# A change to a kernel

A Trainium2 kernel in Tile. Each change is traced through the code before it is run; then its result is given, and at the end why.

## The inputs

From the reference program:

~~~python
D_MODEL = 1024
BATCH = 1
SEQ = 512
DEPTH = 1
CTX_LEN = 256
GRID_W = 64
EPS = 1e-6
HG_HEADS = 4
HG_DK = 128
HG_DV = 128
HG_KDIM = HG_HEADS * HG_DK
HG_WIDTH = HG_HEADS * HG_DV
CHUNK = 32
HY_WIDTH = 512
HY_SHORT = 3
HY_EMB = 33
HY_FILTER_HIDDEN = 64
HY_FILTER_SCALE = 0.05
HY_DECAY_TARGET = 1e-2
HY_FAST_PCT = 0.3
HY_SLOW_PCT = 1.5
SPLIT_POINTS = (HG_KDIM, 2 * HG_KDIM, 3 * HG_KDIM, 3 * HG_KDIM + HG_WIDTH,
                3 * HG_KDIM + 2 * HG_WIDTH, 3 * HG_KDIM + 2 * HG_WIDTH + 3 * HY_WIDTH)
IN_WIDTH = 3 * HG_KDIM + 2 * HG_WIDTH + 3 * HY_WIDTH + 2 * D_MODEL
N_GROUPS = 4
EXPERTS_PER_GROUP = 8
TOP_K = 2
D_EXPERT = 512
kernel_name = "hybrid_hgrn2_hyena_hmoe_dit_block"
F32 = jnp.float32
~~~

The reference program's inputs, by name, type and shape:

~~~text
x: float32 [1, 512, 1024]
c: float32 [1, 1024]
ctx: float32 [1, 256, 1024]
c_ctx: float32 [1024]
ada_w: float32 [1, 1024, 6144]
ada_b: float32 [1, 6144]
norm1_g: float32 [1, 1024]
norm2_g: float32 [1, 1024]
w_in: float32 [1, 1024, 6144]
hgrn_lb: float32 [2, 2, 512]
hgrn_norm_g: float32 [1, 128]
hy_conv_w: float32 [1, 3, 1536]
hy_conv_b: float32 [1, 1536]
hy_filt_w1: float32 [1, 33, 64]
hy_filt_b1: float32 [1, 64]
hy_filt_freq1: float32 [1, 64]
hy_filt_w2: float32 [1, 64, 64]
hy_filt_b2: float32 [1, 64]
hy_filt_freq2: float32 [1, 64]
hy_filt_w3: float32 [1, 64, 1024]
hy_d: float32 [1, 512]
w_proj_a: float32 [1, 512, 1024]
w_proj_b: float32 [1, 512, 1024]
w_out: float32 [1, 1024, 1024]
moe_router_g_w: float32 [1, 1024, 4]
moe_router_g_b: float32 [1, 4]
moe_router_e_w: float32 [1, 4, 1024, 8]
moe_router_e_b: float32 [1, 4, 8]
moe_w_gate: float32 [1, 4, 8, 1024, 512]
moe_w_up: float32 [1, 4, 8, 1024, 512]
moe_w_down: float32 [1, 4, 8, 512, 1024]
final_norm_g: float32 [1024]
~~~

## The kernel

This version passes the check below. Parts that the changes do not touch are left out, as marked.

~~~python
import math
from contextlib import ExitStack
import concourse.bass as bass
import concourse.tile as tile
from concourse import mybir
from concourse.bass import ds
from concourse._compat import with_exitstack
F32 = mybir.dt.float32
F32R = mybir.dt.float32r
BF = mybir.dt.bfloat16
I32 = mybir.dt.int32
AF = mybir.ActivationFunctionType
OP = mybir.AluOpType
AX = mybir.AxisListType
P = 128
T = 512
NT = 4
TC = 256
D = 1024
KD = 8
H = 4
EPS = 1e-6
NE = 32
CAP = 64
NEXTRA = 15
NA = 19
NB = 23
NJ = 14
NU = 3
N8 = 10
FIX = 4
W1 = 8
# ... lines 33 to 35 left out
ORD = (5, 3, 2, 7, 6, 0, 4, 1)
LEAD = 2
BIG = 16
LAG = 4
ADA = 2
NV = 5
NW = 12
LK = (4, 2)
PN = ()
K0 = 12
K1 = 0
PLAN = (26, 28, 36, 38, 44, 54, 57, 62, 76, 80, 84, 94, 112)
TWO_PI_HI = 6.28125
TWO_PI_LO = 2.0 * math.pi - 6.28125
MAGIC = 12582912.0
C_ID, C_MF, C_MD, C_ONE, C_TRI, C_TOK, C_WT, C_I32, C_HALF, C_N = 0, 128, 256, 288, 416, 544, 548, 580, 612, 614
@with_exitstack
def kernel_body(ctx: ExitStack, tc: tile.TileContext, a, out, dbg=None):
    nc = tc.nc
    V, G = nc.vector, nc.gpsimd
    dbg = dbg or {}
    PSUM = bass.MemoryType.PSUM
    NOSYNC = mybir.DependencyInfo(mybir.DependencyClass.NoSync, mybir.DependencyReason.DATA)
    def dump(name, tile_ap, idx=None):
        if name in dbg:
            dst = dbg[name] if idx is None else dbg[name][idx]
            nc.sync.dma_start(dst, tile_ap)
    const = ctx.enter_context(tc.tile_pool(name="const", bufs=1))
    dram = ctx.enter_context(tc.tile_pool(name="dram", bufs=1, space=bass.MemoryType.DRAM))
    pp = ctx.enter_context(tc.tile_pool(name="pp", bufs=1, space=PSUM))
    base = ctx.enter_context(tc.tile_pool(name="base", bufs=1))
    mid = ctx.enter_context(tc.tile_pool(name="mid", bufs=1))
    front = ExitStack()
    fp = front.enter_context(tc.tile_pool(name="front", bufs=1))
    def ps_mm(shape=(P, 512)):
        return pp.tile(list(shape), F32, name="ps_mm", tag="mm", bufs=4)
    def ps_t(shape=(P, 512)):
        return pp.tile(list(shape), F32, name="ps_t", tag="t", bufs=4)
    def th(name, shape=(P, 512), dt=F32):
        return fp.tile(list(shape), dt, name=name, tag="h", bufs=NB)
    def tj(name, shape=(P, 512), dt=F32):
        return fp.tile(list(shape), dt, name=name, tag="j", bufs=NJ)
    def ts(name, shape=(P, 512), dt=F32):
        return fp.tile(list(shape), dt, name=name, tag="s", bufs=3)
    def ta(name, shape=(P, 2, 512), dt=F32):
        return mid.tile(list(shape), dt, name=name, tag="a", bufs=NA)
    def unit(name, shape, dt=F32):
        return base.tile(list(shape), dt, name=name, tag="w8", bufs=NU)
    gate, users = [None], []
    def act(o, i, f, **kw):
        r = nc.scalar.activation(o, i, f, **kw)
        if f not in (AF.Copy, AF.Identity, AF.Square):
            users.append(r)
            if gate[0] is not None:
                tc.add_manual_dep(r.ins, gate[0].ins.name, NOSYNC, reason="activation table")
        return r
    def act_set(name):
        p = nc.scalar.preload_act_table_set(name)
        for r in users:
            tc.add_manual_dep(p.ins, r.ins.name, NOSYNC, reason="activation table")
        users.clear()
        gate[0] = p
    EXPLN, SIGM, SILU = "natural_log_exp_and_others", "sigmoid_and_others", "silu_and_others"
    def mm(o, l, r, start=True, stop=True):
        nc.tensor.matmul(o, l, r, start=start, stop=stop)
    def mm3(o, l, r, start, stop):
        mm(o, l[1], r[0], start, False)
        mm(o, l[0], r[1], False, False)
        mm(o, l[0], r[0], False, stop)
    def split(view, shape):
        hi = fp.tile(list(shape), F32R, name="wh", tag="wh", bufs=2)
        lo = fp.tile(list(shape), F32R, name="wl", tag="wl", bufs=2)
        act(hi, view, AF.Copy)
        V.tensor_sub(lo, view, hi)
        return hi, lo
    def later(r):
        return tc.keep_in_program_order(r)
    cst = const.tile([P, C_N], F32, name="cst")
# ... lines 114 to 118 left out
    cT = const.tile([P, 2, KD], F32, name="cT")
# ... lines 120 to 128 left out
    eps_t = const.tile([P, 1], F32, name="eps_t")
# ... lines 130 to 146 left out
    zero = const.tile([P, 512], BF, name="zero")
    V.memset(zero, 0.0)
    def warm(n):
        p = ps_t()
        for i in range(n):
            mm(p, zero[:, 0:P], zero)
    V.tensor_copy(fw[0:33, 0, 64:P], fw[0:33, 0, 0:64])
    V.tensor_copy(fw[0:64, 1, 64:P], fw[0:64, 1, 0:64])
    pf = const.tile([P, 4], F32, name="pf")
    prm = const.tile([P, P], F32, name="prm", tag="prm")
    def cw(w, n):
        return prm[:, w * 12 + n:w * 12 + n + 1]
    def cb(n):
        return prm[:, 36 + n:37 + n]
    def hyd(n):
        return prm[:, 48 + n:49 + n]
    ng = prm[:, 68:69]
    xs_d = dram.tile([T, D], F32, name="xs_d")
    mrow_d = dram.tile([4, D], F32, name="mrow_d")
    ada_v = a["ada_w"][0].rearrange("(p k) n -> p k n", k=KD)
    w_in_v = a["w_in"][0].rearrange("(k p) n -> p k n", p=P)
    def columns2(c0, c1):
        w = unit("wi", (P, 2, KD, P))
        nc.sync.dma_start(w[:, 0], w_in_v[:, :, c0:c0 + P])
        nc.sync.dma_start(w[:, 1], w_in_v[:, :, c1:c1 + P])
        return w[:, 0], w[:, 1]
    def columns(c0):
        w = unit("wi", (P, KD, 256))
        nc.sync.dma_start(w, w_in_v[:, :, c0:c0 + 256])
        return w[:, :, 0:P], w[:, :, P:2 * P]
# ... lines 177 to 188 left out
    for k in range(KD):
        if k == NU:
            for m in range(4):
                nc.sync.dma_start(tabf[m], a["k_tabf"][:, m])
        aws.append(unit("aw", (P, 2048)))
        nc.sync.dma_start(aws[k], ada_v[:, k, 0:2048])
    firsts = columns2(2560, 3072)
    pada = ps_mm()
    def ada_row(k):
        for j in range(4):
            mm(pada[32 * j:32 * j + 32], ccs[:, k, :], aws[k][:, j * 512:(j + 1) * 512], k == 0, k == KD - 1)
    order = ExitStack()
    order.enter_context(tc.manual_schedule(engines={mybir.EngineType.PE, mybir.EngineType.DVE}))
    warm(W1)
    pz = ps_t()
    mm(pz, fw[0:33, 0], zT[0:33])
# ... lines 205 to 208 left out
    ccs = const.tile([P, KD, 32], F32, name="ccs")
    V.memset(ccs, 0.0)
    act_set(SILU)
    for j in range(2):
        act(ccs[:, :, j], cT[:, j, :], AF.Silu)
    def sin_layer(ps, b, f, nm):
        x = tj(nm + "a")
        V.tensor_scalar(x, ps, pf[:, b:b + 1], pf[:, f:f + 1], op0=OP.add, op1=OP.mult)
        n = tj(nm + "n")
        V.tensor_scalar(n, x, 1.0 / (2.0 * math.pi), MAGIC, op0=OP.mult, op1=OP.add)
        V.tensor_scalar(n, n, MAGIC, None, op0=OP.subtract)
        V.scalar_tensor_tensor(x, n, -TWO_PI_HI, x, op0=OP.mult, op1=OP.add)
        V.scalar_tensor_tensor(x, n, -TWO_PI_LO, x, op0=OP.mult, op1=OP.add)
        V.tensor_scalar(x, x, 3.1415925, -3.1415925, op0=OP.min, op1=OP.max)
        s = tj(nm + "s")
        act(s, x, AF.Sin)
        return s
# ... lines 226 to 233 left out
    h2f = sin_layer(pz, 2, 3, "f2")
    warm(W3)
    act_set(EXPLN)
    def rstd_of(x, nm, junk, n=D):
        ss = const.tile([P, 1], F32, name=nm + "s", tag="st", bufs=8)
        act(junk, x, AF.Square, accum_out=ss)
        act(ss, ss, AF.Ln, scale=1.0 / n, bias=eps_t)
        r = const.tile([P, 1], F32, name=nm + "r", tag="st", bufs=8)
        act(r, ss, AF.Exp, scale=-0.5)
        return r
    hp, hm, xn = [], [], []
    def filters(m):
        for j, (dst, nm) in enumerate(((hp, "hp"), (hm, "hm"))):
            ph = ps_t()
            mm(ph, h2f[:, m * P:(m + 1) * P], w3[:, j])
            x = tj(f"{nm}{m}")
            V.tensor_mul(x, ph, dec[m])
            dst.append(x)
    def normed(i):
        r = rstd_of(xts[i], "x", th("junk", (P, D), BF))
        xn.append(ta("xn", (P, D)))
        V.tensor_scalar(xn[i], xts[i], r, None, op0=OP.mult)
    def dft_steps(b, srcs_c, srcs_s, new, r, hold=False):
        for cs, src in ((0, srcs_c), (2, srcs_s)):
            p2 = []
            for par in range(2):
                p = ps_mm() if hold and cs and not par else ps_t()
                for aa in range(2):
                    mm(p, tabf[cs + par][:, aa, b * P:(b + 1) * P], src[par * 2 + aa], aa == 0, aa == 1)
                p2.append(p)
                if par == 0:
# ... lines 265 to 277 left out
    def dft(b, srcs_c, srcs_s, new):
        r = []
        for _ in dft_steps(b, srcs_c, srcs_s, new, r):
            pass
        return r
    def new_a():
        t = ta("spec")
        return t[:, 0], t[:, 1]
# ... lines 286 to 313 left out
    VLO = (0, 2, 4, 6)
    def turned(k, pool):
        p = pool()
        for i in range(NT):
            nc.tensor.transpose(p[:, i * P:(i + 1) * P], xn[i][:, k * P:(k + 1) * P], ident)
        return p
# ... lines 320 to 328 left out
    gc = const.tile([P, 2, KD], F32, name="gc", tag="gc")
    sc = const.tile([P, 2, KD], F32, name="sc")
    def by_k(x):
        return x.rearrange("p (j k) -> p k j", k=4)
    def shift_scale(j):
        V.tensor_add(by_k(sc[:, j]), pc[:, :, 0, :, j], by_k(prm[:, 81:89]))
        V.tensor_add(by_k(gc[:, j]), pc[:, :, 1, :, j], by_k(prm[:, 89:97]))
        V.scalar_tensor_tensor(gc[:, j], gc[:, j], 1.0, prm[:, 73:81], op0=OP.add, op1=OP.mult)
# ... lines 337 to 340 left out
    ws = [[fp.tile([P, KD, P], F32R, name=n, tag=n, bufs=2) for n in ("wh", "wl")] for w in firsts]
    pair = [ps_mm() for w in ws]
    def high(j):
        act(ws[j][0], firsts[j], AF.Copy)
    def low(j, eng):
        eng.tensor_sub(ws[j][1], firsts[j], ws[j][0])
    def partial(j, k):
        hi, lo = ws[j]
        mm3(pair[j], (hi[:, k], lo[:, k]), (hT[k][:, 0], hT[k][:, 1]), k == 0, k == KD - 1)
    raw = []
    def ready(k):
        if k + 5 < KD:
            pre.append(turned(k + 5, (ps_t, ps_mm, ps_t)[k]))
        raw.append(ts("hraw"))
        g, s = gc[:, 0, k:k + 1], sc[:, 0, k:k + 1]
        V.tensor_scalar(raw[k], pre[k], g, s, op0=OP.mult, op1=OP.add)
        hT.append(ta("hT", dt=F32R))
        act(hT[k][:, 0], pre[k], AF.Identity, scale=g, bias=s)
    def rest(k):
        (V if k in VLO else G).tensor_sub(hT[k][:, 1], raw[k], hT[k][:, 0])
# ... lines 361 to 380 left out
    def parts_of(w):
        return split(w, (P, KD, P))
    def times_x(w):
        p = ps_mm()
        for k in range(KD):
            mm3(p, (w[0][:, k], w[1][:, k]), (hT[k][:, 0], hT[k][:, 1]), k == 0, k == KD - 1)
        return p
    def times_ctx(w):
        q = ps_mm((P, TC))
        for k in range(KD):
            mm3(q, (w[0][:, k], w[1][:, k]), (hcT[k // 2][:, k % 2, 0], hcT[k // 2][:, k % 2, 1]), k == 0, k == KD - 1)
        return q
    def proj(w):
        return times_x(parts_of(w))
    def conv3(u, p, n):
        act(u, p, AF.Identity, scale=cw(1, n), bias=cb(n))
        V.scalar_tensor_tensor(u[:, 1:T], p[:, 0:T - 1], cw(0, n), u[:, 1:T], op0=OP.mult, op1=OP.add)
        V.scalar_tensor_tensor(u[:, 0:T - 1], p[:, 1:T], cw(2, n), u[:, 0:T - 1], op0=OP.mult, op1=OP.add)
# ... lines 399 to 423 left out
    def weights():
        for j in range(1, 4):
            yield from columns2(2560 + P * j, 3072 + P * j)
        for j in range(0, 4, 2):
            yield from columns(3584 + P * j)
        for h in range(4):
            yield from columns2(512 + P * h, 1024 + P * h)
            yield from columns2(1536 + P * h, P * h)
        for c in range(2):
            yield from columns(2048 + 256 * c)
# ... lines 434 to 438 left out
    def evac(n, p):
        if n < 8:
            j = n // 2
            if n % 2 == 0:
                conv3(u[j], p, j)
            else:
                x1 = tj("x1")
                conv3(x1, p, 4 + j)
                G.tensor_mul(u[j], u[j], x1)
        else:
            conv3(x0[n - 8], p, n)
    wsrc = weights()
    seq = [parts_of(next(wsrc))]
    evac(0, pair[0])
    ncx = norm_ctx()
    last = pair[1]
    def advance(n):
        nonlocal last
        p = times_x(seq.pop(0))
        seq.append(parts_of(next(wsrc)))
        evac(n - 1, last)
        last = p
# ... lines 461 to 465 left out
    last = times_x(seq.pop(0))
    seq.append(parts_of(next(wsrc)))
    ut = []
    for m in range(4):
# ... lines 470 to 479 left out
    Y = []
# ... lines 481 to 503 left out
    def new_j():
        return tj("dx"), tj("dy")
    seq.append(parts_of(next(wsrc)))
    r0 = dft(0, ut, ut, new_j)
    y0 = product(0, r0)
    evac(8, last)
    next(y0)
    last = times_x(seq.pop(0))
    seq.append(parts_of(next(wsrc)))
    next(y0)
    r1 = dft(1, ut, ut, new_j)
# ... lines 515 to 517 left out
    last = times_x(seq.pop(0))
    seq.append(parts_of(next(wsrc)))
    next(y1)
    evac(10, last)
    last = times_x(seq.pop(0))
    seq.append(parts_of(next(wsrc)))
    next(y1)
    next(y1)
    evac(11, last)
    Z, ZC, VB, VC, Q, S = {}, {}, {}, {}, {}, {}
    def gate_of(h, d, w):
        p, q = times_x(w), times_ctx(w)
        if d == 0:
            ZC[h] = tj("zc", (P, 2, TC))
        Z[d, h] = tj("z")
        act(Z[d, h], p, AF.Copy)
        V.tensor_copy(ZC[h][:, d], q)
    gate_of(0, 0, seq.pop(0))
    yb = []
    for j in range(4):
# ... lines 538 to 553 left out
        yb.append((hl[:, 0], hl[:, 1]))
    seq.append(parts_of(next(wsrc)))
    gate_of(0, 1, seq.pop(0))
    order.close()
    order.enter_context(tc.manual_schedule(engines={mybir.EngineType.PE}))
    seq.append(parts_of(next(wsrc)))
    lbc = const.tile([P, 3, 8], F32, name="lbc")
    mx = const.tile([P, 8], F32, name="lbm")
    V.tensor_max(mx, prm[:, 52:60], prm[:, 60:68])
    e01 = const.tile([P, 2, 8], F32, name="lbe")
# ... lines 564 to 570 left out
    def lb(d, h):
        return lbc[:, 0, d * 4 + h:d * 4 + h + 1]
    def oml(d, h):
        return lbc[:, 1, d * 4 + h:d * 4 + h + 1]
    smask = fp.tile([P, T + 32], F32, name="smask")
# ... lines 576 to 578 left out
    def steps_x(w, p):
        for k in range(KD):
            mm3(p, (w[0][:, k], w[1][:, k]), (hT[k][:, 0], hT[k][:, 1]), k == 0, k == KD - 1)
            yield 2
    def steps_ctx(w, q):
        for k in range(KD):
            mm3(q, (w[0][:, k], w[1][:, k]), (hcT[k // 2][:, k % 2, 0], hcT[k // 2][:, k % 2, 1]), k == 0, k == KD - 1)
            yield 1
    def following():
        seq.extend(parts_of(w) for w in [next(wsrc, None)] if w is not None)
    def value_query(h):
        w, p, q = seq.pop(0), ps_mm(), ps_mm((P, TC))
# ... lines 591 to 616 left out
    def gate_steps(h, d):
        w, p, q = seq.pop(0), ps_mm(), ps_mm((P, TC))
        yield from steps_x(w, p)
        Z[d, h] = tj("z")
        act(Z[d, h], p, AF.Copy)
        yield from steps_ctx(w, q)
        following()
        if d == 0:
            ZC[h] = tj("zc", (P, 2, TC))
        V.tensor_copy(ZC[h][:, d], q)
    gr = []
    def readout_gates():
        for n in range(4):
            w, p = seq.pop(0), ps_mm()
            yield from steps_x(w, p)
            following()
            x = tj("g")
            act(x, p, AF.Copy)
            gr.append(x)
    def sig_head(h):
        act_set(SIGM)
        sgc = th("sgc", (P, 2, TC))
        act(sgc, ZC[h], AF.Sigmoid)
        act(ZC[h], ZC[h], AF.Sigmoid, scale=-1.0)
        sg = []
        for d in range(2):
            sg.append(th("sg"))
            act(sg[d], Z[d, h], AF.Sigmoid)
            act(Z[d, h], Z[d, h], AF.Sigmoid, scale=-1.0)
        act_set(EXPLN)
        for d in range(2):
            act(sgc[:, d], sgc[:, d], AF.Ln, scale=oml(d, h), bias=lb(d, h))
            act(sg[d], sg[d], AF.Ln, scale=oml(d, h), bias=lb(d, h))
        return sgc, sg
    at = fp.tile([P, 4, P], F32, name="at", tag="at")
    atd = fp.tile([P, 4, 32], F32, name="atd")
# ... lines 653 to 681 left out
    def r4(x):
        return x.rearrange("p (b l c) -> p b l c", l=4, c=32)
    def r16(x):
        return x.rearrange("p (j c) -> p j c", c=32)
    def gla(d, h, lf):
# ... lines 687 to 699 left out
        E = const.tile([P, 4, 4], F32, name="E", tag="E", bufs=2)
# ... lines 701 to 711 left out
        F = const.tile([P, 4, 16], F32, name="F", tag="F", bufs=2)
# ... lines 713 to 732 left out
        KU = th("KU")
# ... lines 734 to 825 left out
    def readout(h):
        ot, sq = late.pop(0)
        act(sq, sq, AF.Ln, bias=eps_t)
        act(sq, sq, AF.Exp, scale=-0.5)
        V.tensor_mul(ot, ot, sq)
        O[h] = ot
    O, late = {}, []
    def fill(h):
        yield from value_query(h)
        if h < 3:
            for d in range(2):
                yield from gate_steps(h + 1, d)
        else:
            yield from readout_gates()
    PLACES = PLAN
    at_, pos = [], 0
    for h in range(4):
# ... lines 843 to 847 left out
        for cost in fill(h):
            pos += cost
            while at_ and at_[0][0] <= pos:
                _, hh, c = at_.pop(0)
                next(c, None)
                if late:
                    readout(hh)
    while at_:
        _, hh, c = at_.pop(0)
        next(c, None)
    if late:
# ... lines 859 to 861 left out
    def branch_cols(j, c0):
        w = unit("wp", (P, 4, 512))
        nc.sync.dma_start(w, wp_v[j][:, :, c0:c0 + 512])
        return [w[:, :, i * P:(i + 1) * P] for i in range(4)]
    def times_y(w, y):
        p = ps_mm()
        for k in range(4):
            mm3(p, (w[0][:, k], w[1][:, k]), y[k], k == 0, k == 3)
        return p
    ada = dict(n=0, loads=[], full=[])
    def ada_load():
        n = ada["n"]
        ada["n"] += 1
        if n < 2 * KD:
            c0 = 2048 + 2048 * (n // KD)
            ws = [th("ada") for j in range(4)]
            for j in range(4):
                nc.sync.dma_start(ws[j], ada_v[:, n % KD, c0 + j * 512:c0 + (j + 1) * 512])
            ada["loads"].append((n, ws))
    def ada_step():
        n, ws = ada["loads"].pop(0)
        half, k = divmod(n, KD)
        if k == 0:
            ada["acc"] = [th("acc") for j in range(4)]
        for w, acc in zip(ws, ada["acc"]):
            if k == 0:
                V.tensor_scalar(acc, w, ccs[:, k, 0:1], None, op0=OP.mult)
            else:
                V.scalar_tensor_tensor(acc, w, ccs[:, k, 0:1], acc, op0=OP.mult, op1=OP.add)
        if k == KD - 1:
            ada["full"].append((ada["acc"], half))
        ada_load()
    def ada_end():
        if not ada["full"]:
            return
        acc, half = ada["full"].pop(0)
        c0 = 2048 + 2048 * half
        brow = th("brow")
        G.memset(brow, 0.0)
# ... lines 901 to 905 left out
        V.scalar_tensor_tensor(mr, p, float(P), brow, op0=OP.mult, op1=OP.add)
        nc.scalar.dma_start(mrow_d.rearrange("m (j n) -> (m j) n", n=512)[4 * half:4 * half + 4], mr[0:128:32])
    def halves(hi, lo, w):
        act(hi, w, AF.Copy)
        V.tensor_sub(lo, w, hi)
        return hi, lo
    def gates():
        wg, wb = {}, {}
        def gate_cols(j, n):
            if j < 2:
                wg[j, n] = columns((5120, 4096)[j] + n * P)
        gate_cols(0, 0)
        for j in range(2):
            wb[j, 0] = branch_cols(1 - j, 0)
            for n in range(8):
# ... lines 921 to 930 left out
                if n == 3:
                    wb[j, 4] = branch_cols(1 - j, 4 * P)
    act_set(SIGM)
    order.enter_context(tc.manual_schedule(engines={mybir.EngineType.PE, mybir.EngineType.DVE}))
    for i in range(ADA):
# ... lines 936 to 938 left out
    def advance(f, y=None):
        p = f(seq.pop(0)) if y is None else f(seq.pop(0), y)
        seq.extend(w for w in [next(gsrc, None)] if w is not None)
        return p
    ya, gb = [], []
# ... lines 944 to 964 left out
    def out_raw(kk, hf):
        w = unit("wo", (P, 4, 512))
        nc.sync.dma_start(w, w_out_v[:, 4 * kk:4 * kk + 4, hf * 512:(hf + 1) * 512])
        return w
    def row(m, tile_):
        nc.gpsimd.dma_start(tile_, mrow_d[m:m + 1, :].to_broadcast([P, D]))
# ... lines 971 to 974 left out
    c0 = const.tile([P, 36], F32, name="c0")
    nc.sync.dma_start(c0[:, 0:4], a["moe_router_g_b"].to_broadcast([P, 4]))
    nc.sync.dma_start(c0[:, 4:36], a["moe_router_e_b"].rearrange("o g e -> o (g e)").to_broadcast([P, 32]))
    L = const.tile([P, NT, 36], F32, name="L")
    ss = const.tile([P, 2, NT], F32, name="ss")
    mk = const.tile([P, 3, KD], F32, name="mk")
    mp = const.tile([P, 3, KD], F32, name="mp")
# ... lines 982 to 988 left out
        for hf in range(2):
# ... lines 990 to 1008 left out
    def mixed(n):
        hl = ta("mix", dt=F32R)
        act(hl[:, 0], es[n], AF.Copy)
        V.tensor_sub(hl[:, 1], es[n], hl[:, 0])
        mix.append((hl[:, 0], hl[:, 1]))
# ... lines 1014 to 1033 left out
    mixed(7)
    act_set(EXPLN)
    raw1 = [out_raw(kk, 1) for kk in range(2)]
    xacc = []
# ... lines 1038 to 1056 left out
    def steps(g, n=KD):
        for i in range(n):
            next(g)
# ... lines 1060 to 1078 left out
    def next_wo1():
        k = len(wo1)
        if k < 6:
            hl = tj("woh", dt=F32R), tj("wol", dt=F32R)
        else:
            hl = fp.tile([P, 2, 512], F32R, name="wo", tag=("wh", "wl")[k - 6], bufs=2)
            hl = hl[:, 0], hl[:, 1]
        w = raw1[k // 4][:, k % 4]
        G.tensor_mul(w, w, gt1[1])
        wo1.append(halves(*hl, w))
    def beside(o, r):
        steps(o, 4)
        next(r)
        steps(o, 2)
        next(r)
        steps(o, 2)
# ... lines 1095 to 1099 left out
    V.tensor_scalar(ss[:, 0], ss[:, 0], 1.0 / D, EPS, op0=OP.mult, op1=OP.add)
    wsrc = [a["moe_w_gate"][0].rearrange("g j (p k) f -> (g j) p k f", k=8),
            a["moe_w_up"][0].rearrange("g j (p k) f -> (g j) p k f", k=8),
            a["moe_w_down"][0].rearrange("g j (p k) d -> (g j) p k d", k=4)]
    def fetch_a(u, e, half):
        w = [ta("ew", (P, 2, 512)) for i in range(2)]
        for i in range(2):
            nc.sync.dma_start(w[i], wsrc[u][e][:, 4 * half + 2 * i:4 * half + 2 * i + 2])
        return [w[i // 2][:, i % 2] for i in range(4)]
    AA = const.tile([P, 2, NT, NE], BF, name="AA", tag="prm")
    A, A1 = AA[:, 0], AA[:, 1]
    gm3 = const.tile([P, 3, NT], F32, name="gm3", tag="gc")
    gm, m12 = gm3[:, 0], gm3[:, 1:3]
    rs = fp.tile([P, 512], F32, name="rs", tag="at")
# ... lines 1114 to 1149 left out
    def finish(i):
        yield from router(i, 1)
        r = const.tile([P, 1], F32, name="r2", tag="st", bufs=8)
# ... lines 1153 to 1180 left out
    next(f[1])
    for n in range(KD - LEAD):
        steps(g[2], 1)
        steps(g[3], 1)
        if n < 2:
            next(f[1])
        if n == 2:
            for _ in ro[0]:
                next(ro[1], None)
            next(f[0])
            next(f[1])
    steps(g[3], LEAD - 1)
    next(f[2])
    steps(g[3], 1)
    next(f[2])
    next(f[2])
    next(f[3])
    steps(ro[2], R2)
    next(f[3])
    next(f[3])
    for _ in ro[3]:
        next(ro[2], None)
    warm(W4)
    pq = ps_t((P, NT + 1, NE))
    mm(pq, zero[:, 0:P], zero[:, 0:(NT + 1) * NE], True, False)
    mm(pq[:, 0:NT], tri_b, A, False, False)
    for i in range(NT):
        mm(pq[:, i + 1:], one_b, A[:, i:i + 1].to_broadcast([P, NT - i, NE]), False, i == NT - 1)
    dump("L", L)
    front.close()
    stream = ctx.enter_context(tc.tile_pool(name="stream", bufs=1, reuse_waits="tile"))
    post = ctx.enter_context(tc.tile_pool(name="post", bufs=1, reuse_waits="tile"))
    def pt_(name, shape, tag=None, bufs=1, dt=F32):
        return post.tile(list(shape), dt, name=name, tag=tag or name, bufs=bufs)
    def unit2(name, shape, n):
        if n < NV:
            return stream.tile(list(shape), F32, name=name, tag="va", bufs=NV)
        return post.tile(list(shape), F32, name=name, tag="vb", bufs=N8 - NV)
    gt2 = ta("gt2", (P, D))
    iota = pt_("iota", (P, T))
    G.iota(iota, pattern=[[1, T]], base=1, channel_multiplier=0, allow_small_or_imprecise_dtypes=True)
    next(f[2])
    next(f[3])
    row(3, gt2)
    i32 = cst[:, C_I32:C_I32 + 32]
    def rt(name, shape, dt=F32):
        return pt_(name, [P] + list(shape), dt=dt)
    def one_hot(pl, n, apart=False):
        oh = pt_("oh", (P, NT, 4, CAP), "oh", 1, F32R)
        for i, k in [(i, 1) for i in range(NT)] if apart else [(0, NT)]:
            V.tensor_tensor(oh[:, i:i + k, 0:n], iota[:, None, None, 0:CAP].to_broadcast([P, k, n, CAP]),
                            pl[:, i:i + k, :, None].to_broadcast([P, k, n, CAP]), op=OP.is_equal)
        return oh
    place = rt("place", (NT, NE))
    V.scalar_tensor_tensor(place, pq[:, 0:NT], 1.0, A, op0=OP.add, op1=OP.mult)
    oh0 = one_hot(place[:, :, 0:4], 4, True)
    order.close()
    cnt = rt("cnt", (NE,))
    V.tensor_copy(cnt, pq[:, NT])
    eg = rt("eg", (NT, 4))
    V.tensor_tensor(eg, L[:, :, 0:4], gm[:, :, None].to_broadcast([P, NT, 4]), op=OP.subtract)
    act(eg, eg, AF.Exp)
    ptop = rt("ptop", (NT,))
    V.tensor_reduce(ptop, eg, axis=AX.X, op=OP.add)
    V.reciprocal(ptop, ptop)
    W = rt("W", (2, NT))
    V.tensor_sub(W[:, 1], m12[:, 1], m12[:, 0])
    act(W[:, 1], W[:, 1], AF.Exp)
    V.tensor_scalar(W[:, 0], W[:, 1], 1.0, None, op0=OP.add)
    V.reciprocal(W[:, 0], W[:, 0])
    V.tensor_mul(W[:, 0], W[:, 0], ptop)
    V.tensor_mul(W[:, 1], W[:, 0], W[:, 1])
    aux = rt("aux", (NT, NE, 2))
    V.tensor_copy(aux[:, :, :, 0], cst[:, C_TOK:C_TOK + 4][:, :, None].to_broadcast([P, NT, NE]))
    t1 = pt_("t1", [P, NT, NE], "r32", 2)
    V.tensor_tensor(t1, A1, W[:, 0][:, :, None].to_broadcast([P, NT, NE]), op=OP.mult)
    t2 = pt_("t2", [P, NT, NE], "r32", 2)
    V.tensor_tensor(t2, A, A1, op=OP.subtract)
    V.tensor_tensor(t2, t2, W[:, 1][:, :, None].to_broadcast([P, NT, NE]), op=OP.mult)
    V.tensor_add(aux[:, :, :, 1], t1, t2)
    act_set(SILU)
    ring = [0]
    swap = {}
    def expert(s):
        if s < FIX:
            return s
        if s not in swap:
            swap[s] = nc.values_load(ids[0:1, s:s + 1], engines=[mybir.EngineType.SP], min_val=0, max_val=NE - 1)
        return swap[s]
    def fetch(u, e, half):
        k = 4 if u < 2 else 2
        n = ring[0] % (NU + N8)
        ring[0] += 1
        w = unit("ew", (P, k, 2048 // k)) if n < NU else unit2("ew", (P, k, 2048 // k), n - NU)
        ks = slice(k * half, k * half + k)
        if isinstance(e, int):
            nc.sync.dma_start(w, wsrc[u][e][:, ks])
        else:
            nc.sync.dma_start(w, wsrc[u][ds(e, 1)].rearrange("o p k f -> (o p) k f")[:, ks])
        return [w[:, i] for i in range(k)]
    def load2(u, j):
        r = [[], []]
        for half in range(2):
            for hh in range(2):
                r[hh] += early[hh] if u == 1 and half == 1 and j == 0 else fetch(u, expert(2 * j + hh), half)
        return r
    def slot_info(oh, sel, auxs):
        p = ps_t((P, 2))
        for hh in range(2):
            for i in range(NT):
                mm(p[64 * hh:64 * hh + 64], oh[:, i, sel[hh]].bitcast(F32), auxs[hh][:, i, :], i == 0, i == NT - 1)
        si = pt_("si", (P, 4), "si", 4)
        V.tensor_copy(si[:, 0:2], p)
        return si
    def spread(si, half=None):
        o = pt_("ohw", (P, T), "ohw", 2, F32R)
        if half is None:
            V.tensor_scalar(o, iota, si[:, 0:1], None, op0=OP.is_equal)
        else:
            V.tensor_scalar(o, iota, si[:, 0:1], half, op0=OP.is_equal, op1=OP.mult)
        return o
    def gather(oh, n, xg, ks):
        for k in range(*ks, 2):
            p = ps_t((P, 2, 4, CAP))
            for j in range(2):
                for i in range(NT):
                    for part in (1, 0):
                        mm(p[:, j, 0:n], hh2[i][part][:, k + j::8], oh[:, i, 0:n], i == 0 and part == 1,
                           i == NT - 1 and part == 0)
            for j in range(2):
                g, s = (mp[:, m, k + j:k + j + 1] for m in (1, 0))
                for m in range(0, n, 2):
                    w = min(2, n - m)
                    o = xg[m // 2][:, k + j, 0:w * CAP].rearrange("p (a b) -> p a b", b=CAP)
                    if m == 0:
                        act(o, p[:, j, m:m + w], AF.Identity, scale=g, bias=s)
                    else:
                        V.tensor_scalar(o, p[:, j, m:m + w], g, s, op0=OP.mult, op1=OP.add)
    def infos(oh, q):
        return [slot_info(oh, (2 * m, 2 * m + 1), [aux[:, :, 4 * q + 2 * m + hh] for hh in range(2)])
                for m in range(2)]
    def prepare(q):
        oh = one_hot(place[:, :, 4 * q:4 * q + 4], 4)
        xg = [ta("xg", (P, KD, P)) for m in range(2)]
        gather(oh, 4, xg, (0, KD))
        return list(zip(xg, infos(oh, q)))
    def hidden(j, xg, more=None, xe=None):
        gu, ge = [], []
        for u in range(2):
            w = load2(u, j)
            p = ps_mm()
            for k in range(KD):
                if k == 4 and more is not None:
                    more()
                    more = None
                for hh in range(2):
                    mm(p[64 * hh:64 * hh + 64], xg[:, k, 64 * hh:64 * hh + 64], w[hh][k], k == 0, k == KD - 1)
            gu.append(p)
            if xe is not None:
                ge.append(one_mm(xe, w[0]))
        hd = pt_("hd", (P, 512), "hid", 1)
        act(hd, gu[0], AF.Silu)
        V.tensor_mul(hd, hd, gu[1])
        return hd if xe is None else (hd, one_hidden(ge))
    def turn(hd):
        p = ps_t((P, 4, P))
        for k in range(4):
            nc.tensor.transpose(p[:, k], hd[:, k::4], ident)
        hT = pt_("hT", (P, 4, P), "hT", 1)
        act(hT, p, AF.Copy)
        return hT
    def parts(yf, n):
        yh, yl = ta("yh", dt=F32R), ta("yl", dt=F32R)
        for hf in range(n):
            act(yh[:, hf], yf[:, hf], AF.Copy)
            G.tensor_sub(yl[:, hf], yf[:, hf], yh[:, hf])
        return yh, yl
    def down(j, hT, si, he=None, sie=None):
        w = load2(2, j)
        py = [ps_mm() for hf in range(2)]
        for k in range(4):
            for hf in range(2):
                for hh in range(2):
                    mm(py[hf][64 * hh:64 * hh + 64], hT[:, k, 64 * hh:64 * hh + 64],
                       w[hh][k][:, hf * 512:(hf + 1) * 512], k == 0, k == 3)
        yf = ta("y")
        for hf in range(2):
            V.scalar_tensor_tensor(yf[:, hf], py[hf], si[:, 1:2], gt2[:, hf * 512:(hf + 1) * 512],
                                   op0=OP.mult, op1=OP.mult)
        yh, yl = parts(yf, 2)
        if he is not None:
            one_add(sie, *one_down(he, w[0], sie))
        return si, yh, yl
    def add(i, hf, ow, yh, yl):
        p = ps_t()
        mm(p, ow[:, i * P:(i + 1) * P], yl, True, False)
        mm(p, ow[:, i * P:(i + 1) * P], yh, False, True)
        xs = xacc[i][:, hf * 512:(hf + 1) * 512]
        V.tensor_add(xs, xs, p)
    def add_back(si, yh, yl):
        ow = spread(si)
        for i in range(NT):
            for hf in range(2):
                add(i, hf, ow, yh[:, hf], yl[:, hf])
    def one_gather(pl, au):
        oh = one_hot(pl, 1)
        xe = ta("xe", (P, KD, P))
        gather(oh, 1, [xe], (0, KD))
        return xe, slot_info(oh, (0, 0), [au, au])
    def one_mm(xe, w):
        p = ps_mm((P, P, 2))
        for k in range(KD):
            for hh in range(2):
                mm(p[64 * hh:64 * hh + 64], xe[:, k, 0:CAP],
                   w[k].rearrange("p (c k) -> p c k", k=4)[:, :, 2 * hh:2 * hh + 2], k == 0, k == KD - 1)
        return p
    def one_hidden(ge):
        t = ta("he").rearrange("p a b -> p (a b)")
        hd, hT = t[:, 0:256].rearrange("p (c k) -> p c k", k=2), t[:, 256:512].rearrange("p (k a b) -> p k a b", k=2, a=2)
        act(hd, ge[0], AF.Silu)
        V.tensor_mul(hd, hd, ge[1])
        p = ps_t((P, 2, 2, CAP))
        for k in range(2):
            nc.tensor.transpose(p[:, k], hd[:, :, k], ident)
        act(hT, p, AF.Copy)
        return hT
    def one_down(hT, w, si):
        py = ps_mm()
        for k in range(4):
            for hf in range(2):
                mm(py[64 * hf:64 * hf + 64], hT[:, k % 2, k // 2], w[k][:, hf * 512:(hf + 1) * 512], k == 0, k == 3)
        yf = ta("y")
        for hf in range(2):
            r = slice(64 * hf, 64 * hf + 64)
            V.scalar_tensor_tensor(yf[r, 0], py[r], si[r, 1:2], gt2[r, hf * 512:(hf + 1) * 512],
                                   op0=OP.mult, op1=OP.mult)
        return parts(yf, 1)
    def one_add(si, yh, yl):
        for hf in range(2):
            ow = spread(si, cst[:, C_HALF + hf:C_HALF + hf + 1])
            for i in range(NT):
                add(i, hf, ow, yh[:, 0], yl[:, 0])
    def extra(n):
        q = pt_("q", (P, NT, NE), "r32", 2)
        V.tensor_scalar(q[:, 0], xo[:, 1], n, None, op0=OP.is_le)
        V.scalar_tensor_tensor(q[:, 0], xo[:, 2], n, q[:, 0], op0=OP.is_gt, op1=OP.mult)
        s = pt_("s", (P, 4), "xs", 1)
        V.scalar_tensor_tensor(q[:, 1], q[:, 0], 1.0, idf, op0=OP.mult, op1=OP.mult, accum_out=s[:, 0:1])
        V.tensor_scalar(q[:, 1], xo[:, 1], n, -1.0, op0=OP.subtract, op1=OP.add)
        V.scalar_tensor_tensor(q[:, 2], q[:, 1], float(CAP), q[:, 0], op0=OP.mult, op1=OP.mult, accum_out=s[:, 1:2])
        ei = pt_("ei", (P, 1), "ei", 1, I32)
        V.tensor_copy(ei, s[:, 0:1])
        e = nc.values_load(ei[0:1, 0:1], engines=[mybir.EngineType.SP], min_val=0, max_val=NE - 1)
        t = pt_("t", (P, NT, NE), "r32", 2)
        au = pt_("au", (P, NT, 2), "xau", 1)
        pl = pt_("pl", (P, NT, 1), "xpl", 1)
        qb = q[:, 0][:, None, :].to_broadcast([P, NT, NE])
        V.tensor_copy(au[:, :, 0], aux[:, :, 0, 0])
        V.tensor_tensor(t, aux[:, :, :, 1], qb, op=OP.mult)
        V.tensor_reduce(au[:, :, 1], t, axis=AX.X, op=OP.add)
        V.tensor_tensor(t, place, qb, op=OP.mult)
        V.tensor_reduce(pl[:, :, 0], t, axis=AX.X, op=OP.add)
        V.tensor_scalar(pl, pl, s[:, 1:2], None, op0=OP.add)
        xe, si = one_gather(pl, au)
        ge = [one_mm(xe, fetch(u, e, 0) + fetch(u, e, 1)) for u in range(2)]
        one_add(si, *one_down(one_hidden(ge), fetch(2, e, 0) + fetch(2, e, 1), si))
    xgs = [ta("xg", (P, KD, P)) for m in range(2)]
    gather(oh0, 4, xgs, (0, 4))
    hd = hidden(0, xgs[0], lambda: gather(oh0, 4, xgs, (4, KD)))
    ready = list(zip(xgs, infos(oh0, 0)))
    cm = rt("cm", (NE,))
    V.scalar_tensor_tensor(cm, i32, float(FIX), cnt, op0=OP.is_ge, op1=OP.mult)
    tm = rt("tm", (2,))
    sel = rt("sel", (2, NE))
    V.tensor_reduce(tm[:, 0:1], cm, axis=AX.X, op=OP.max)
    V.tensor_scalar(cm, cm, tm[:, 0:1], -64.0, op0=OP.is_ge, op1=OP.mult)
    V.tensor_add(cm, cm, i32)
    V.tensor_reduce(tm[:, 1:2], cm, axis=AX.X, op=OP.min)
    V.tensor_scalar(sel[:, 0], cm, tm[:, 1:2], None, op0=OP.is_equal)
    V.tensor_scalar(sel[:, 1], sel[:, 0], -1.0, 1.0, op0=OP.mult, op1=OP.add)
    def exchange(x, n, nm):
        sb, nb = (sel[:, m][:, None, :].to_broadcast([P, n, NE]) for m in range(2))
        t = pt_("t", (P, NT, NE), "r32", 2)[:, 0:n]
        v = rt(nm, (n, 2))
        V.tensor_tensor(t, x, sb, op=OP.mult)
        V.tensor_reduce(v[:, :, 0], t, axis=AX.X, op=OP.add)
        V.tensor_copy(v[:, :, 1], x[:, :, BIG])
        V.tensor_tensor(t, sb, v[:, :, 1:2].to_broadcast([P, n, NE]), op=OP.mult)
        V.tensor_tensor(x, x, nb, op=OP.mult)
        V.tensor_tensor(x, x, t, op=OP.add)
        V.tensor_copy(x[:, :, BIG], v[:, :, 0])
    idf = rt("idf", (NE,))
    V.tensor_copy(idf, i32)
    exchange(idf[:, None, :], 1, "xi")
    ids = rt("ids", (NE,), I32)
    V.tensor_copy(ids, idf)
    exchange(place, NT, "xp")
    exchange(aux[:, :, :, 1], NT, "xa")
    exchange(cnt[:, None, :], 1, "xc")
    V.tensor_scalar(cnt[:, BIG:BIG + 1], cnt[:, BIG:BIG + 1], -float(CAP), None, op0=OP.add)
    xo = rt("xo", (3, NE))
    V.tensor_scalar(xo[:, 0], cnt, float(CAP), None, op0=OP.is_gt)
    for m in range(2, T // CAP):
        V.scalar_tensor_tensor(xo[:, 0], cnt, float(m * CAP), xo[:, 0], op0=OP.is_gt, op1=OP.add)
    one_n = rt("one_n", (NE,), BF)
    V.memset(one_n, 1.0)
    V.tensor_tensor_scan(xo[:, 2], one_n, xo[:, 0], 0.0, op0=OP.mult, op1=OP.add)
    V.tensor_sub(xo[:, 1], xo[:, 2], xo[:, 0])
    nxi = rt("nxi", (1,), I32)
    V.tensor_copy(nxi, xo[:, 2, NE - 1:NE])
    def fetch_last(hf):
        r = []
        for hh in range(2):
            n = ring[0] % (NU + N8)
            ring[0] += 1
            r.append(unit("ew", (P, 4, 512)) if n < NU else unit2("ew", (P, 4, 512), n - NU))
        src = [wsrc[2][ds(expert(NE - 2 + hh), 1)].rearrange("o p k f -> (o p) k f") for hh in range(2)]
        for k in range(0, 4, LK[hf]):
            for hh in range(2):
                nc.sync.dma_start(r[hh][:, k:k + LK[hf]], src[hh][:, k:k + LK[hf], hf * 512:(hf + 1) * 512])
        return r
    JB = BIG // 2
    xg, si = ready.pop(0)
    y, be, bs = None, None, None
    for j in range(NE // 2):
        if j % 2 == 1 and j < NE // 2 - 1:
            ready += prepare((j + 1) // 2)
        if j == JB - 1:
            pb_ = rt("pb_", (NT, 1))
            V.tensor_scalar(pb_, place[:, :, BIG:BIG + 1], -float(CAP), None, op0=OP.add)
            be, bs = one_gather(pb_, aux[:, :, BIG])
        if j == NE // 2 - 1:
            break
        hT = turn(hd)
        if y is not None:
            add_back(*y)
        if j == JB:
            y = down(j, hT, si, he, bs)
        else:
            y = down(j, hT, si)
        xg, si = ready.pop(0)
        if j + 1 == JB:
            hd, he = hidden(j + 1, xg, xe=be)
        else:
            hd = hidden(j + 1, xg)
    fgr = ta("fgr", (P, D))
    nc.sync.dma_start(fgr[0:1], a["final_norm_g"][None, :])
    wd = [fetch_last(hf) for hf in range(2)]
    add_back(*y)
    V.tensor_scalar(place[:, :, BIG], place[:, :, BIG], -float(CAP), None, op0=OP.add)
    nx = rt("nx", (1,))
    V.memset(nx, -1.0)
    rv = nc.values_load(nxi[0:1, 0:1], min_val=0, max_val=NEXTRA)
    with tc.If(rv > 0):
        with tc.For_i(0, NEXTRA, 1):
            V.tensor_scalar(nx, nx, 1.0, None, op0=OP.add)
            extra(nx)
    act_set(EXPLN)
    order.enter_context(tc.manual_schedule(engines={mybir.EngineType.PE, mybir.EngineType.DVE}))
    V.tensor_scalar(fgr[0:1], fgr[0:1], float(P), None, op0=OP.mult)
    fg = [ps_mm() for hf in range(2)]
    for hf in range(2):
        mm(fg[hf], ones_m[0:1], fgr[0:1, hf * 512:(hf + 1) * 512])
    fs = ta("fs")[:, 0]
    act(fs, fg[0], AF.Copy)
    hT = turn(hd)
    ow = spread(si).bitcast(F32)
    yf = ta("y")
    sf = const.tile([P, 2, NT], F32, name="sf", tag="ss")
    o = [ta("o", (P, D)) for i in range(NT)]
    py = [ps_mm() for hf in range(2)]
    def last_down(hf, ks):
        for k in ks:
            for hh in range(2):
                mm(py[hf][64 * hh:64 * hh + 64], hT[:, k, 64 * hh:64 * hh + 64], wd[hf][hh][:, k], k == 0, k == 3)
    def scaled(hf):
        V.scalar_tensor_tensor(yf[:, hf], py[hf], si[:, 1:2], gt2[:, hf * 512:(hf + 1) * 512],
                               op0=OP.mult, op1=OP.mult)
    def half_of(x, hf):
        return x[:, hf * 512:(hf + 1) * 512]
    def last_add(i, hf):
        xs = half_of(xacc[i], hf)
        V.tensor_add(xs, xs, ps[i])
        act(half_of(o[i], hf), xs, AF.Square, accum_out=sf[:, hf, i:i + 1])
        if hf == 0:
            G.tensor_mul(xs, xs, fs)
    def normed(i):
        r = const.tile([P, 1], F32, name="r3", tag="st", bufs=8)
        act(r, sf[:, 1, i:i + 1], AF.Ln, scale=1.0 / D, bias=sf[:, 0, i:i + 1])
        act(r, r, AF.Exp, scale=-0.5)
        if i in PN:
            G.tensor_scalar(half_of(o[i], 0), half_of(xacc[i], 0), r, None, op0=OP.mult)
        else:
            act(half_of(o[i], 0), half_of(xacc[i], 0), AF.Copy, scale=r)
        V.scalar_tensor_tensor(half_of(o[i], 1), half_of(xacc[i], 1), r, fg[1], op0=OP.mult, op1=OP.mult)
        nc.sync.dma_start(out[0, i * P:(i + 1) * P], o[i])
    warm(K0)
    ps = [ps_t() for i in range(NT)]
    last_down(0, range(4))
    scaled(0)
    yh, yl = ta("yh", dt=F32R)[:, 0], ta("yl", dt=F32R)[:, 0]
    act(yh, yf[:, 0], AF.Copy)
    G.tensor_sub(yl, yf[:, 0], yh)
    last_down(1, range(2))
    last_down(1, range(2, 4))
    for i in range(NT):
        mm(ps[i], ow[:, i * P:(i + 1) * P].bitcast(F32R), yh, True, False)
        mm(ps[i], ow[:, i * P:(i + 1) * P].bitcast(F32R), yl, False, True)
    for i in range(3):
        last_add(i, 0)
    scaled(1)
    last_add(3, 0)
    V.tensor_scalar(sf[:, 0], sf[:, 0], 1.0 / D, EPS, op0=OP.mult, op1=OP.add)
    for i in range(NT):
        mm(ps[i], ow[:, i * P:(i + 1) * P], yf[:, 1])
    for i in range(NT):
        last_add(i, 1)
        if i > 0:
            normed(i - 1)
    normed(NT - 1)
    order.close()
_INS = ['x', 'c', 'ctx', 'c_ctx', 'ada_w', 'ada_b', 'norm1_g', 'norm2_g', 'w_in', 'hgrn_lb', 'hgrn_norm_g',
        'hy_conv_w', 'hy_conv_b', 'hy_filt_w1', 'hy_filt_b1', 'hy_filt_freq1', 'hy_filt_w2', 'hy_filt_b2',
        'hy_filt_freq2', 'hy_filt_w3', 'hy_d', 'w_proj_a', 'w_proj_b', 'w_out', 'moe_router_g_w',
        'moe_router_g_b', 'moe_router_e_w', 'moe_router_e_b', 'moe_w_gate', 'moe_w_up', 'moe_w_down',
        'final_norm_g']
def constants():
    import numpy as np
    from ml_dtypes import bfloat16 as bf
    f = np.float32
    p = np.arange(P)
    cst = np.zeros((P, C_N), f)
    cst[:, C_ID:C_ID + P] = np.eye(P)
    cst[:, C_MF:C_MF + P] = p[:, None] <= p[None, :]
    cst[:, C_MD:C_MD + 32] = p[:, None] % 32 >= np.arange(32)[None, :]
    cst[:, C_ONE:C_ONE + P] = 1.0 / P
    cst[:, C_TRI:C_TRI + P] = p[:, None] < p[None, :]
    cst[:, C_TOK:C_TOK + 4] = np.arange(4)[None, :] * P + p[:, None] + 1
    cst[:, C_I32:C_I32 + 32] = np.arange(32)[None, :]
    cst[:, C_HALF] = p < 64
    cst[:, C_HALF + 1] = p >= 64
    cst[:, C_WT:C_WT + NE] = NE - np.arange(NE)[None, :]
    q = D // 4
    om = (f(1.0) / np.power(f(10000.0), np.arange(q, dtype=f) / f(q), dtype=f)).astype(f)
    def emb(n):
        g = (np.arange(n, dtype=f)[:, None] * om[None, :]).astype(np.float64)
        return np.concatenate([np.sin(g), np.cos(g)], axis=1).astype(f)
    t = np.arange(T)
    e = emb(8)
    parts = []
    for _ in range(3):
        parts.append(e.astype(bf))
        e = e - parts[-1].astype(f)
    hot = (np.arange(8)[:, None] == t[None, :] // 64).astype(bf)
    row = np.stack([np.concatenate(parts), np.concatenate([hot] * 3)], axis=1)
    cpos = emb(64)[p % 64]
    order = np.concatenate([2 * np.arange(256), 2 * np.arange(256) + 1])
    tl = np.linspace(0.0, 1.0, T, dtype=f)
    bands = 16
    ang = ((f(2.0 * math.pi) * np.arange(T, dtype=f) / f(T))[:, None]
           * np.linspace(1e-4, bands - 1, bands, dtype=f)[None, :]).astype(np.float64)
    z = np.concatenate([tl[:, None], np.cos(ang), -np.sin(ang)], axis=1).astype(f)
    z = np.ascontiguousarray(z[order].T)
    dl = np.abs(np.linspace(math.log(1e-2) / 1.5, math.log(1e-2) / 0.3, 512, dtype=f))
    dec = np.exp((-tl[:, None] * dl[None, :]).astype(np.float64)).astype(f)[order].reshape(4, P, 512)
    fr = (2 * np.arange(256) + 1)[:, None]
    te = 2 * np.arange(256)[None, :]
    th = [((fr * (te + s)) % 2048) * (np.pi / 1024.0) for s in (0, 1)]
    mats = [np.cos(th[0]), np.cos(th[1]), np.sin(th[0]), np.sin(th[1])]
    tabf = np.stack([m.T.reshape(2, P, 256).transpose(1, 0, 2) for m in mats], axis=1).astype(f)
    tabi = np.stack([(m / 512.0).reshape(2, P, 256).transpose(1, 0, 2) for m in mats], axis=1).astype(f)
    return {k: np.ascontiguousarray(v) for k, v in
            dict(k_cst=cst, k_row=row, k_cpos=cpos, k_z=z, k_dec=dec, k_tabf=tabf, k_tabi=tabi).items()}
def build(nc, inputs, dbg_shapes=None):
    import numpy as _np
    arrays, aps = {}, {}
    for name in _INS:
        arrays[f"in_{name}_dram"] = _np.ascontiguousarray(inputs[name])
    for name, v in constants().items():
        arrays[f"in_{name}_dram"] = v
    for key, v in arrays.items():
        aps[key[3:-5]] = nc.dram_tensor(key, v.shape, mybir.dt.from_np(v.dtype), kind="ExternalInput").ap()
    out = nc.dram_tensor("out_0_dram", (1, T, D), F32, kind="ExternalOutput").ap()
    dbg = {k: nc.dram_tensor(f"dbg_{k}", s, F32, kind="ExternalOutput").ap() for k, s in (dbg_shapes or {}).items()}
    with tile.TileContext(nc) as tc:
        kernel_body(tc, aps, out, dbg)
    return arrays
def kernel(**inputs):
    import concourse.bacc as _bacc
    from concourse.bass_utils import run_bass_kernel_spmd as _run
    nc = _bacc.Bacc("TRN2", target_bir_lowering=False, num_devices=1)
    arrays = build(nc, inputs)
    r = _run(nc, [arrays], core_ids=[0])
    return r.results[0]["out_0_dram"]
~~~

## The check

Each version is built for the chip and then run in the instruction-level simulator with its race detector on. The run must end, and the outputs must be finite and agree with the reference within bounds. A version can fail by a data race, a semaphore race, a deadlock, NaN or inf, wrong values, a read of memory that it has not written, or a refusal by the build. The simulator fills memory that was never written with NaN and refuses most reads of bytes that still belong to an earlier tile. Tile gives a tile its slot at its first write; tiles of one tag take their slots in the order in which the code first writes them, while other ready work may be reordered; a deadlock over slots is found when the kernel is built. The race detector takes semaphore waits and drains, with what follows from them, as order. Queue order serves between TensorE's matmuls and transposes, except in the row-tile case below; on another engine it does not order a compute instruction's write after an earlier compute instruction's read, whatever the distance. It also counts as data races, when nothing orders them, two engines on one PSUM bank and 32-partition quadrant, reads included; two matmuls from different row tiles of one tiling mode into one bank and quadrant; and two Pool instructions in which different Q7 cores both read or both write the same 16 partitions, the cores being counted from each operand's start partition. A wait on an engine's compute instruction covers its earlier compute instructions. Most reads of SBUF or PSUM bytes last written under another tensor's name are refused, padding included.

## Change 1, to the kernel above

~~~diff
--- before.py
+++ after.py
@@ -1324,10 +1324,10 @@
         xg = [ta("xg", (P, KD, P)) for m in range(2)]
         gather(oh, 4, xg, (0, KD))
         return list(zip(xg, infos(oh, q)))
-    def hidden(j, xg, more=None, xe=None):
+    def hidden(j, xg, more=None, xe=None, ws=None):
         gu, ge = [], []
         for u in range(2):
-            w = load2(u, j)
+            w = load2(u, j) if ws is None else ws[u]
             p = ps_mm()
             for k in range(KD):
                 if k == 4 and more is not None:
@@ -1509,8 +1509,6 @@
             pb_ = rt("pb_", (NT, 1))
             V.tensor_scalar(pb_, place[:, :, BIG:BIG + 1], -float(CAP), None, op0=OP.add)
             be, bs = one_gather(pb_, aux[:, :, BIG])
-        if j == NE // 2 - 1:
-            break
         hT = turn(hd)
         if y is not None:
             add_back(*y)
@@ -1519,14 +1517,16 @@
         else:
             y = down(j, hT, si)
         xg, si = ready.pop(0)
+        if j + 1 == NE // 2 - 1:
+            break
         if j + 1 == JB:
             hd, he = hidden(j + 1, xg, xe=be)
         else:
             hd = hidden(j + 1, xg)
     fgr = ta("fgr", (P, D))
     nc.sync.dma_start(fgr[0:1], a["final_norm_g"][None, :])
+    wl = [load2(u, NE // 2 - 1) for u in range(2)]
     wd = [fetch_last(hf) for hf in range(2)]
-    add_back(*y)
     V.tensor_scalar(place[:, :, BIG], place[:, :, BIG], -float(CAP), None, op0=OP.add)
     nx = rt("nx", (1,))
     V.memset(nx, -1.0)
@@ -1535,16 +1535,17 @@
         with tc.For_i(0, NEXTRA, 1):
             V.tensor_scalar(nx, nx, 1.0, None, op0=OP.add)
             extra(nx)
-    act_set(EXPLN)
     order.enter_context(tc.manual_schedule(engines={mybir.EngineType.PE, mybir.EngineType.DVE}))
     V.tensor_scalar(fgr[0:1], fgr[0:1], float(P), None, op0=OP.mult)
+    ow = spread(si).bitcast(F32)
     fg = [ps_mm() for hf in range(2)]
     for hf in range(2):
         mm(fg[hf], ones_m[0:1], fgr[0:1, hf * 512:(hf + 1) * 512])
     fs = ta("fs")[:, 0]
     act(fs, fg[0], AF.Copy)
+    hd = hidden(NE // 2 - 1, xg, lambda: add_back(*y), ws=wl)
+    act_set(EXPLN)
     hT = turn(hd)
-    ow = spread(si).bitcast(F32)
     yf = ta("y")
     sf = const.tile([P, 2, NT], F32, name="sf", tag="ss")
     o = [ta("o", (P, D)) for i in range(NT)]
@@ -1574,7 +1575,6 @@
             act(half_of(o[i], 0), half_of(xacc[i], 0), AF.Copy, scale=r)
         V.scalar_tensor_tensor(half_of(o[i], 1), half_of(xacc[i], 1), r, fg[1], op0=OP.mult, op1=OP.mult)
         nc.sync.dma_start(out[0, i * P:(i + 1) * P], o[i])
-    warm(K0)
     ps = [ps_t() for i in range(NT)]
     last_down(0, range(4))
     scaled(0)
~~~

### Trace

1. Hunks in order.
- `hidden` gains `ws=None`, and `w` comes from `ws[u]` when it is given. This touches the weight ring units.
- The loop loses its break before `turn`.
- The break moves to after `xg, si = ready.pop(0)`, so `hidden(15)` is no longer run inside the loop.
- `wl = [load2(u, NE // 2 - 1) for u in range(2)]` is put before `wd`, and `add_back(*y)` is removed there. Tags w8, va and vb are touched, and a, ohw and t lifetimes change.
- `act_set(EXPLN)` moves. `ow` moves up. `hidden(15, xg, lambda: add_back(*y), ws=wl)` now runs after the `If`. This touches mm and t banks and tag hid.
- `warm(K0)` is removed, with its t tile.

2. Loop trips. At j=0, `hidden(0)` has already run, then come turn, down(0) and hidden(1). At j=7, `prepare(4)` and `one_gather` run, then down(7) and hidden(8, xe=be). At j=13, `prepare(7)` gives xg14 and xg15, then down(13) and hidden(14). At j=14, `turn(hd)`, `add_back` of y13 and down(14) run, xg15 and its si are popped, and the break follows. All 16 pairs are still handled. `ready` is empty afterwards, and `xg`, `si`, `y` are the right ones. Indices close.

3. PSUM. Could tag mm run out after the `If`? fg[0] and fg[1] take two slots, gu[0] and gu[1] take two. fg[0] frees after `act(fs, fg[0], AF.Copy)`, and gu frees after `V.tensor_mul(hd, hd, gu[1])`. py[0] and py[1] then have three free slots beside fg[1]. Long-lived tiles such as gt2 share tag a with many short ones, so slots come from a free pool and not by strict rotation. In tag t, the add tiles are freed by their V.tensor_add. This closes.

4. Tag ohw has 2 slots. `ow = spread(si)` holds one, and `add_back`'s own `spread` takes the other once extra's are done. This closes.

5. Activation tables. `hidden` uses Silu before the new `act_set(EXPLN)`, and SILU is the active set from earlier. This closes.

6. Weight ring. `fetch` uses `ring[0] % 13`: positions 0-2 are w8 (3 slots), 3-7 are va (5 slots) and 8-12 are vb (N8 - NV = 5 slots). Fetches before `wl`: pair 0 makes 4 + 2 + 4 = 10, because `early` replaces two. Pairs 1 to 14 make 12 each, 168. The ring stands at 178, and 178 mod 13 = 9.

7. `wl` makes 8 fetches at positions 9,10,11,12,0,1,2,3. `wd` makes 4 at 4,5,6,7. The ring is at 190, position 8. Twelve of the thirteen slots are then filled.

8. Who reads them? `wl` is read only by `hidden(NE // 2 - 1, ..., ws=wl)`, after the `If`. `wd` is read only by `last_down`, later still. So w8 holds three tiles, va five and vb four, all unread while the `If` body is scheduled.

9. Can `extra` get its six units? `ge = [one_mm(xe, fetch(u, e, 0) + fetch(u, e, 1)) for u in range(2)]` takes positions 8,9,10,11, all vb. One vb slot is free. Each next half might take it after the previous half's matmuls, since `one_mm` reads k=0..3 before 4..7. Then `fetch(2, e, 0) + fetch(2, e, 1)` takes 12 (vb) and 0 (w8).

10. Position 0 is `unit("ew", ...)` in w8 with NU = 3. All three slots belong to `wl` units at positions 0, 1 and 2, whose last readers come after the loop. The DMA inside the `If` waits for a release by matmuls behind the block, and an `If` is scheduled as a unit that cannot interleave with what follows. That is a cycle, whatever the runtime value of `rv`, since the body is always built.

11. Does the old code avoid it? There `hidden(15)` ran before the `If`, so only `wd` at positions 4-7 stayed held, and w8 and vb were released. The removed early `hidden` carried that release.

12. Tag a, 19 slots. gt2 takes one. xacc (4) and the hh2 parts (apparently 8) are allocated in lines left out, so 13 is an estimate. It fits j=7 exactly: xg8, xg9, xe, yf, yh, yl bring it to 19. Now fgr, xg15, yh14 and yl14 live across the loop, making 17, and `extra` needs yf, yh and yl together in `parts`. That would be 20, a second shortage, less firm than step 10.

13. Other data. `y` and `xg` are written before the `If`, and `si` has tag bufs 4, with `extra` taking one at a time. No read precedes its writer.

14. Weighing. The w8 shortage of step 10 follows from printed lines alone and holds on any schedule, and tag a likely adds a second. Both are met while building, before any value is computed. The forecast is a slot deadlock.

Verdict before the run: it deadlocks (chance of passing: 3 in 100).

### Result

The version deadlocked.

~~~text
DeadlockException: Deadlock detected!
Tile xe_8256 (needed by I-8212, BassTileConditionalBlock from kernel.py::1534) is waiting for a slot of tag 'a' of pool 'mid' (bufs=19); only 17 of that tag's slots are held (by fgr_8147, gt2_4814, h2h_4679, h2h_4683, h2h_4817, h2h_4823, h2l_4680, h2l_4684, h2l_4818, h2l_4824, xacc_4309, xacc_4311, xacc_4313, xacc_4315, xg_7815, yh_8141, yl_8142), but this control-flow block can't start until as many are free as its body uses.
If the tiles on a line above must be live at the same time, raise bufs= for their tag or give some of them another tag.
  line 1672, in kernel: arrays = build(nc, inputs)
  line 1665, in build: with tile.TileContext(nc) as tc:
~~~

## Trying a fix

Step 12 found this shortage: the message's 17 held slots of tag 'a', including xg_7815, yh_8141 and yl_8142, leave 2 for the block that needs xe_8256. Step 10's weight slots would still block it. Running the block between add_back of pair 13 and down(14) relieves both.

~~~diff
--- before.py
+++ after.py
@@ -1356,6 +1356,6 @@
             G.tensor_sub(yl[:, hf], yf[:, hf], yh[:, hf])
         return yh, yl
-    def down(j, hT, si, he=None, sie=None):
-        w = load2(2, j)
+    def down(j, hT, si, he=None, sie=None, w=None):
+        w = load2(2, j) if w is None else w
         py = [ps_mm() for hf in range(2)]
         for k in range(4):
@@ -1513,4 +1513,6 @@
         if y is not None:
             add_back(*y)
+        if j == NE // 2 - 2:
+            break
         if j == JB:
             y = down(j, hT, si, he, bs)
@@ -1518,14 +1520,9 @@
             y = down(j, hT, si)
         xg, si = ready.pop(0)
-        if j + 1 == NE // 2 - 1:
-            break
         if j + 1 == JB:
             hd, he = hidden(j + 1, xg, xe=be)
         else:
             hd = hidden(j + 1, xg)
-    fgr = ta("fgr", (P, D))
-    nc.sync.dma_start(fgr[0:1], a["final_norm_g"][None, :])
-    wl = [load2(u, NE // 2 - 1) for u in range(2)]
-    wd = [fetch_last(hf) for hf in range(2)]
+    wq = load2(2, j)
     V.tensor_scalar(place[:, :, BIG], place[:, :, BIG], -float(CAP), None, op0=OP.add)
     nx = rt("nx", (1,))
@@ -1536,4 +1533,10 @@
             V.tensor_scalar(nx, nx, 1.0, None, op0=OP.add)
             extra(nx)
+    y = down(j, hT, si, w=wq)
+    xg, si = ready.pop(0)
+    fgr = ta("fgr", (P, D))
+    nc.sync.dma_start(fgr[0:1], a["final_norm_g"][None, :])
+    wl = [load2(u, NE // 2 - 1) for u in range(2)]
+    wd = [fetch_last(hf) for hf in range(2)]
     order.enter_context(tc.manual_schedule(engines={mybir.EngineType.PE, mybir.EngineType.DVE}))
     V.tensor_scalar(fgr[0:1], fgr[0:1], float(P), None, op0=OP.mult)
~~~

Across the block tag a holds gt2, eight h2 tiles, four xacc and xg15: 14, leaving five for xe, he, y, yh and yl. wq takes ring positions 5 to 8, extra 9 to 12, 0 and 1, so vb needs exactly five. Afterwards wl takes 2 to 9 and wd 10 to 12 and 0. The risks are the expert registers first loaded behind the block and Silu's table gate placed before it; both look sound. Chance of passing: 80 in 100.

The patched version passed the check.

The build now finishes and the check passes; the patched version was not run on a chip. Tag `a` and the weight ring were relieved together, so "Step 10's weight slots would still block it" rests on the count and no run tested it alone. The patch cures the fault. It keeps `add_back(*y)` inside the last `hidden`, but gives up loading `wl` and `wd` ahead of the block.

## Why change 1 failed

A Tile `If` is scheduled as one unit, and by the message it starts only when as many slots of a tag are free as its body uses. A tile written before the block whose last reader can only run after it keeps its slot throughout, so where such tiles leave too few slots the wait is circular, whatever `rv` is.

Before the change, `add_back(*y)` and the last pair's `hidden` ran ahead of the block: 14 slots of tag `a` were held, the 13 long-lived ones and `fgr`, and 5 were free.

On a chip. The build stops while the instructions are being ordered, so no program exists and nothing reaches a chip.

The trace in hindsight. The forecast of a slot deadlock was right, but the trace put the weight ring first. Step 12 holds the reported cause, and its guess of eight hh2 parts, resting on left-out lines, is confirmed by the message. It counts three tiles for the body's peak; the body also names `xe` and `he`, five in all.

The message settles what step 14 left at "tag a likely adds a second": the 17 slots held and the three tiles of step 12 exceed 19.

The ring count of steps 6 to 10 recounts correctly, with all three w8 slots held and one more needed. Step 9 lets the `vb` units take turns in one free slot; by the message the block first waits for as many slots as its body uses, so such reuse inside the block cannot be counted on.

To carry over. When work or a load is moved across a Tile `If`, count for every tag that the body of the `If` allocates the slots still held by tiles written before the block whose last reader is inside it or can only run after it, and compare the rest with the slots that the body uses for its new tiles. Count the tags of working tiles as carefully as the weight buffers.
